# A change to a kernel

A Trainium2 kernel in Tile. Each change is traced through the code before it is run; then its result is given, and at the end why.

## The inputs

From the reference program:

~~~python
D_MODEL = 2048
BATCH = 1
SEQ = 1024
DEPTH = 1
PLE_DIM = 256
D_MIX = D_MODEL
D_GLA = D_MIX // 2
D_SB = D_MIX - D_GLA
GLA_HEADS = 4
GLA_DK = (D_GLA // 2) // GLA_HEADS
GLA_DV = D_GLA // GLA_HEADS
GLA_GATE_RANK = 16
GLA_TAU = 16.0
GLA_CHUNK = 64
SB_HEADS = 8
SB_DH = D_SB // SB_HEADS
SB_BLOCK = 128
EPS = 1e-6
GLA_QK = GLA_HEADS * GLA_DK
SPLITS = [GLA_QK, GLA_QK, D_GLA, D_GLA, GLA_GATE_RANK, D_SB, D_SB, D_SB, D_SB]
D_IN = sum(SPLITS)
kernel_name = "hybrid_gla_stickbreaking_parallel_heads"
_drawn_inputs = setup_inputs
def setup_inputs(seed: int = 0) -> dict:
    key = jax.random.key(seed)
    ks = jax.random.split(key, 12)
    f32 = jnp.float32
    x = jax.random.normal(ks[0], (BATCH, SEQ, D_MODEL), f32)
    p = jax.random.normal(ks[1], (DEPTH, BATCH, SEQ, PLE_DIM), f32)
    g_pre = 1.0 + 0.02 * jax.random.normal(ks[2], (DEPTH, D_MODEL), f32)
    w_in = jax.random.normal(ks[3], (DEPTH, D_MODEL, D_IN), f32) * D_MODEL ** -0.5
    w_a2 = jax.random.normal(ks[4], (DEPTH, GLA_GATE_RANK, GLA_QK), f32) * GLA_GATE_RANK ** -0.5
    b_a = 0.1 * jax.random.normal(ks[5], (DEPTH, GLA_QK), f32)
    g_gla_head = 1.0 + 0.02 * jax.random.normal(ks[6], (DEPTH, GLA_DV), f32)
    w_out = jax.random.normal(ks[7], (DEPTH, D_MIX, D_MODEL), f32) * D_MIX ** -0.5
    g_post = 1.0 + 0.02 * jax.random.normal(ks[8], (DEPTH, D_MODEL), f32)
    w_ple_gate = jax.random.normal(ks[9], (DEPTH, D_MODEL, D_MODEL), f32) * D_MODEL ** -0.5
    b_ple_gate = 0.02 * jax.random.normal(ks[10], (DEPTH, D_MODEL), f32)
    w_ple_proj = jax.random.normal(ks[11], (DEPTH, PLE_DIM, D_MODEL), f32) * PLE_DIM ** -0.5
    return {"x": x, "p": p, "g_pre": g_pre, "w_in": w_in, "w_a2": w_a2, "b_a": b_a,
            "g_gla_head": g_gla_head, "w_out": w_out, "g_post": g_post,
            "w_ple_gate": w_ple_gate, "b_ple_gate": b_ple_gate, "w_ple_proj": w_ple_proj}
def setup_inputs(seed=0):
    import zlib
    import numpy as np
    out = dict(_drawn_inputs(seed))
    spreads = {}
    factors = {}
    for name, (base, spread) in spreads.items():
        noise = np.random.default_rng([zlib.crc32(name.encode()), seed]).standard_normal(out[name].shape)
        drawn = base * np.exp(spread * noise) if base else spread * noise
        out[name] = __import__('jax').numpy.asarray(drawn.astype(out[name].dtype))
    for name, factor in factors.items():
        out[name] = (out[name] * factor).astype(out[name].dtype)
    return out
~~~

## The kernel

This version passes the check below.

~~~python
from collections import deque
import functools
import heapq
import itertools
import numpy as np
import concourse.bass as bass
from concourse import mybir
from concourse._compat import with_exitstack
F32 = mybir.dt.float32
F32R = mybir.dt.float32r
U8 = mybir.dt.uint8
U16 = mybir.dt.uint16
AF = mybir.ActivationFunctionType
ALU = mybir.AluOpType
P = 128
D = 2048
T = 1024
HT = 512
KT = D // P
HALVES = (0, 1)
GLA_HEADS = 4
SB_HEADS = 8
DK = 128
TAU = 16.0
EPS = 1e-6
PLE = 256
LEVELS = (64, 32, 16, 8, 4, 2, 1)
OFF_GQ, OFF_GK, OFF_GV, OFF_GG, OFF_LR = 0, 512, 1024, 2048, 3072
OFF_SQ, OFF_SK, OFF_SV, OFF_SG = 3088, 4112, 5136, 6160
def unit_offsets():
    offs = []
    for h in range(GLA_HEADS):
        offs += [OFF_GK + P * h, OFF_GQ + P * h, OFF_GV + 2 * P * h, OFF_GV + 2 * P * h + P]
    for h in range(SB_HEADS):
        offs += [OFF_SK + P * h, OFF_SQ + P * h, OFF_SV + P * h]
    offs += [OFF_GG + P * n for n in range(8)]
    offs += [OFF_SG + P * n for n in range(8)]
    return offs
N_UNITS = len(unit_offsets())
GATE0 = 40
EARLY_GATES = 4
LATE_SOLO = 2
SOLO = 3
RATE_GLA = 1.0
W0, W1, W2 = 3, 6, 1
RATE_SB = 0.9
W3 = 10
L1, L2, PERIOD = 6, 5, 5
D0, D1, D2 = 42, 10, 5
@with_exitstack
def layer(ctx, tc, xT, w_in, w_lr, w_a2, b_a, g_pre, g_head, w_out, g_post,
          w_g, b_g, w_p, pT, ident, masks, sel_in, out):
    nc = tc.nc
    V, A, G, PE = nc.vector, nc.scalar, nc.gpsimd, nc.tensor
    dma = nc.sync.dma_start
    dma2 = nc.sync.dma_start
    const = ctx.enter_context(tc.tile_pool(name="const", bufs=1))
    act = ctx.enter_context(tc.tile_pool(name="act", bufs=1))
    wpool = ctx.enter_context(tc.tile_pool(name="w", bufs=4))
    dram = ctx.enter_context(tc.tile_pool(name="dram", bufs=1, space=bass.MemoryType.DRAM))
    psum = ctx.enter_context(tc.tile_pool(name="psum", bufs=1, space=bass.MemoryType.PSUM))
    serial = [0]
    def nm(base):
        serial[0] += 1
        return f"{base}_{serial[0]}"
    def ps(tag):
        bufs = {"dn": 4, "z": 2, "t": 1, "o": 1}[tag]
        return psum.tile([P, HT], F32, tag=tag, name=nm(tag), bufs=bufs)
    def load_const(ap, dt=F32):
        t = const.tile(list(ap.shape), dt, name=nm("c"))
        dma(t, ap)
        return t
    def mm(o, lhsT, rhs, start, stop):
        PE.matmul(o, lhsT, rhs, start=start, stop=stop)
    def f(t):
        return t.bitcast(F32)
    A.preload_act_table_set("natural_log_exp_and_others")
    gpre_s = load_const(g_pre)
    ones_r = const.tile([P, P], F32R, name="ones_r")
    def split(hi, lo, src, eng=None):
        A.activation(hi, src, AF.Copy)
        (eng or V).tensor_tensor(lo, src, f(hi), op=ALU.subtract)
    def raw_tile():
        return wpool.tile([P, HT], F32, tag="raw", name=nm("raw"), bufs=2)
    new_raw = [raw_tile]
    turn_raw = [0]
    lo_eng = [V]
    def wload(src):
        n = src.shape[-1]
        with tc.high_priority(offset=700):
            raw = new_raw[turn_raw[0] % len(new_raw)]()
            turn_raw[0] += 1
            hi = wpool.tile([P, HT], F32R, tag="hi", name=nm("hi"))
            lo = wpool.tile([P, HT], F32R, tag="lo", name=nm("lo"))
            dma(raw[:, :n], src)
            split(hi[:, :n], lo[:, :n], raw[:, :n], lo_eng[turn_raw[0] % len(lo_eng)])
        return hi, lo
    def act_pair(hf, k):
        return (act.tile([P, HT], F32R, tag=f"h{hf}_{k}", name=nm("ah")),
                act.tile([P, HT], F32R, tag=f"l{hf}_{k}", name=nm("al")))
    def dense(wsrc, acts, halves, evac):
        out_ps = {hf: ps("dn") for hf in halves}
        for q in range(KT // 4):
            hi, lo = wload(wsrc[q])
            for kk in range(4):
                k = 4 * q + kk
                sl = slice(kk * P, (kk + 1) * P)
                for hf in halves:
                    ah, al = acts[hf][k]
                    mm(out_ps[hf], hi[:, sl], ah, k == 0, False)
                    mm(out_ps[hf], lo[:, sl], ah, False, False)
                    mm(out_ps[hf], hi[:, sl], al, False, k == KT - 1)
                if k < KT - 1:
                    step()
        for hf in halves:
            with tc.high_priority(offset=300):
                evac(hf, out_ps[hf])
        step()
    urgent, jobs = deque(), deque()
    rate = [0.0, 0.0]
    def advance(queue):
        while queue:
            if next(queue[0], None) is not None:
                return True
            queue.popleft()
        return False
    def step():
        advance(urgent)
        rate[0] += rate[1]
        while rate[0] >= 1.0:
            rate[0] -= 1.0
            advance(jobs)
    def column_sums(z, src, hi, lo):
        split(hi, lo, src)
        mm(z, ones_r, hi, True, False)
        mm(z, ones_r, lo, False, True)
    def rsqrt_mean(acc, n, dst, new):
        z = ps("z")
        column_sums(z, acc, new(F32R), new(F32R))
        a, y, t = new(), new(), new()
        V.tensor_scalar(a, z, 1.0 / n, EPS, op0=ALU.mult, op1=ALU.add)
        A.activation(y, a, AF.Ln)
        A.activation(y, y, AF.Exp, scale=-0.5)
        V.tensor_tensor(t, y, y, op=ALU.mult)
        V.tensor_tensor(t, t, a, op=ALU.mult)
        V.tensor_scalar(t, t, -0.5, 1.5, op0=ALU.mult, op1=ALU.add)
        V.tensor_tensor(dst, y, t, op=ALU.mult)
    def new_rstd(hf):
        return const.tile([P, HT], F32, tag=f"rstd{hf}", name=nm("rstd"))
    rstd = {}
    def U(n):
        return [w_in[n, q] for q in range(4)]
    x_act = {hf: [None] * KT for hf in HALVES}
    acc = {}
    lr_ps = {0: ps("t"), 1: ps("o")}
    first = [{hf: ps("dn") for hf in HALVES} for _ in range(2)]
    with tc.tile_pool(name="start", bufs=1) as sp:
        ones = sp.tile([P, P], F32, name="ones")
        V.memset(ones, 1.0)
        V.tensor_copy(ones_r, ones)
        warm = ps("z")
        for _ in range(14):
            mm(warm[:, :P], ones, ones, True, True)
        lr_raw = sp.tile([P, KT, 16], F32, name="lr_raw")
        lr_w = sp.tile([P, KT, 32], F32, name="lr_w")
        dma(lr_raw, w_lr)
        G.memset(lr_w, 0.0)
        V.tensor_tensor(lr_w[:, :, :16], lr_raw,
                        gpre_s.rearrange("p (k o) -> p k o", o=1).to_broadcast([P, KT, 16]), op=ALU.mult)
        raws = {hf: [] for hf in HALVES}
        for q in range(4):
            w = [wload(w_in[n, q]) for n in range(2)]
            for kk in range(4):
                k = 4 * q + kk
                sl = slice(kk * P, (kk + 1) * P)
                for hf in HALVES:
                    raw = sp.tile([P, HT], F32, tag="xraw", name=nm("xraw"), bufs=12)
                    dma(raw, xT[hf, k])
                    raws[hf].append(raw)
                    ah, al = act_pair(hf, k)
                    x_act[hf][k] = (ah, al)
                    A.activation(ah, raw, AF.Copy, scale=gpre_s[:, k:k + 1])
                    V.scalar_tensor_tensor(al, raw, gpre_s[:, k:k + 1], f(ah), op0=ALU.mult,
                                           op1=ALU.subtract)
                    sq = sp.tile([P, HT], F32, tag=f"sq{hf}", name=nm("sq"), bufs=2)
                    A.activation(sq, raw, AF.Square)
                    if k == 0:
                        acc[hf] = sq
                    else:
                        nxt = sp.tile([P, HT], F32, tag=f"acc{hf}", name=nm("acc"), bufs=2)
                        (V if hf == 0 else G).tensor_tensor(nxt, sq, acc[hf], op=ALU.add)
                        acc[hf] = nxt
                    for n in range(2):
                        mm(first[n][hf], w[n][0][:, sl], ah, k == 0, False)
                        mm(first[n][hf], w[n][1][:, sl], ah, False, False)
                        mm(first[n][hf], w[n][0][:, sl], al, False, k == KT - 1)
                    if kk == 3:
                        for g in range(4):
                            PE.matmul(lr_ps[hf][32 * g:32 * g + 32], lr_w[:, 4 * q + g], raws[hf][4 * q + g],
                                      start=q == 0, stop=q == 3, tile_position=(0, 32 * g))
        idn, gpost_s, bg_s, ba_s, ghead_s = (load_const(a) for a in (ident, g_post, b_g, b_a, g_head))
        with tc.high_priority(offset=1000):
            for hf in HALVES:
                rstd[hf] = new_rstd(hf)
                rsqrt_mean(acc[hf], D, rstd[hf],
                           lambda dt=F32: sp.tile([P, HT], dt, tag="rs", name=nm("rs"), bufs=3))
    o_d = [[dram.tile([P, HT], F32, name=f"o_d{n}_{hf}") for hf in HALVES] for n in range(KT)]
    og_d = [[dram.tile([P, HT], F32, name=f"og_d{n}_{hf}") for hf in HALVES] for n in range(KT)]
    with tc.tile_pool(name="att", bufs=1, reuse_waits="tile") as ap:
        BUFS = {"u": 12, "E": 2, "X": 2, "s": 2, "q": 1, "v": 1, "b": 1, "st": 2, "o": 1, "eb": 4}
        GLA_BUFS = {"a2": 1, "a2h": 1, "a2c": 1, "lr": 1, "kt": 1, "o2": 1, "mask": 1}
        SB_BUFS = {"E2": 2, "s2": 2}
        own = [tc.tile_pool(name="gla", bufs=1, reuse_waits="tile")]
        own.append(own[0].__enter__())
        def to_sb():
            own[0].__exit__(None, None, None)
            own[0] = tc.tile_pool(name="sb", bufs=1, reuse_waits="tile")
            own[1] = own[0].__enter__()
        def at(tag, shape=(P, HT), dt=F32):
            pool, bufs = (ap, BUFS[tag]) if tag in BUFS else (own[1], {**GLA_BUFS, **SB_BUFS}[tag])
            return pool.tile(list(shape), dt, tag=tag, name=nm(tag), bufs=bufs)
        lrT = at("lr", dt=F32R)
        mask_s = at("mask", (P, P + 512), U8)
        sel = at("E")
        dma(sel[:, :P + 2], sel_in)
        sel_r = at("X", (P, P), F32R)
        V.tensor_copy(sel_r, sel[:, :P])
        pick = const.tile([P, 2], F32, name="pick")
        V.tensor_copy(pick, sel[:, P:P + 2])
        mask_f = at("E")
        dma(mask_f, masks)
        V.tensor_copy(mask_s[:, P:], mask_f)
        V.tensor_copy(mask_s[:, :P], idn)
        def evac_plain(dst, scale=None):
            def go(hf, p):
                dst[hf] = at("u")
                if scale is None:
                    V.tensor_tensor(dst[hf], p, rstd[hf], op=ALU.mult)
                else:
                    V.scalar_tensor_tensor(dst[hf], p, scale, rstd[hf], op0=ALU.mult, op1=ALU.mult)
            return go
        def evac_turned(dst, parts):
            def go(hf, p):
                vt = at("v")
                V.tensor_tensor(vt, p, rstd[hf], op=ALU.mult)
                if parts == 1:
                    dst[hf] = at("u")
                else:
                    dst[hf] = (at("u", dt=F32R), at("u", dt=F32R))
                urgent.append(turn(vt, dst[hf], parts))
            return go
        def turn(vt, dst, parts):
            yield 1
            yield 1
            tp = ps("t")
            for c in range(4):
                PE.transpose(ch(tp, c), ch(vt, c), idn)
            if parts == 1:
                A.activation(dst, tp, AF.Copy)
            else:
                split(*dst, tp)
            yield 1
        def ch(t, c):
            return t[:, c * P:(c + 1) * P]
        def gla(h, kp, qp, vp):
            while urgent:
                yield 1
            a2, a2h, a2c = at("a2", (P, P)), at("a2h", (P, P), F32R), at("a2c", (P, P), F32R)
            dma2(a2, w_a2[:, h * P:(h + 1) * P])
            split(a2h, a2, a2)
            V.tensor_scalar(a2, a2, pick[:, 1:2], None, op0=ALU.mult)
            V.scalar_tensor_tensor(a2c, f(a2h), pick[:, 0:1], a2, op0=ALU.mult, op1=ALU.add)
            S = None
            for hf in HALVES:
                rows = slice(64 * hf, 64 * hf + 64)
                k, q = kp[hf], qp[hf]
                lg = ps("z")
                mm(lg, a2c[rows], lrT[rows], True, True)
                bias = ba_s[:, h:h + 1]
                b = at("b")
                V.tensor_scalar(b, lg, bias, 0.0, op0=ALU.add, op1=ALU.min)
                e = at("E")
                A.activation(e, lg, AF.Abs, bias=bias)
                A.activation(e, e, AF.Exp, scale=-1.0)
                A.activation(e, e, AF.Ln, bias=1.0)
                V.tensor_tensor(b, b, e, op=ALU.subtract)
                for c in range(4):
                    V.tensor_tensor_scan(ch(b, c), ch(b, c), ch(b, c), initial=0.0,
                                         op0=ALU.add, op1=ALU.bypass)
                sc = at("s")
                G.memset(sc, 0.0)
                qe = at("q")
                A.activation(qe, b, AF.Exp, scale=1.0 / TAU)
                b3 = b.rearrange("p (c t) -> p c t", c=4)
                eb = at("eb", (P, 4))
                V.tensor_copy(eb, qe[:, P - 1::P])
                ke = at("E")
                V.tensor_tensor(ke.rearrange("p (c t) -> p c t", c=4),
                                b3[:, :, P - 1:P].to_broadcast([P, 4, P]), b3, op=ALU.subtract)
                A.activation(ke, ke, AF.Exp, scale=1.0 / TAU)
                V.tensor_tensor(ke, ke, k, op=ALU.mult)
                G.tensor_tensor(qe, qe, q, op=ALU.mult)
                for _ in range(W0):
                    yield 1
                def cut(t, hl):
                    r = t.rearrange("p (n two h) -> p n two h", two=2, h=hl)
                    return r[:, :, 0, :], r[:, :, 1, :]
                def factors(hl):
                    n = HT // (2 * hl)
                    b_lo, b_hi = cut(b, hl)
                    ref = b_lo[:, :, hl - 1:hl].to_broadcast([P, n, hl])
                    e = at("E")
                    e_lo, e_hi = cut(e, hl)
                    V.tensor_tensor(e_lo, ref, b_lo, op=ALU.subtract)
                    V.tensor_tensor(e_hi, b_hi, ref, op=ALU.subtract)
                    A.activation(e, e, AF.Exp, scale=1.0 / TAU)
                    x = at("X")
                    x_lo, x_hi = cut(x, hl)
                    V.tensor_tensor(x_lo, e_lo, cut(k, hl)[0], op=ALU.mult)
                    V.tensor_tensor(x_hi, e_hi, cut(q, hl)[1], op=ALU.mult)
                    return x
                def upper(t, hl):
                    r = t.rearrange("p (c n two h) -> p c n two h", c=4, two=2, h=hl)
                    return r[:, :, :, 1, :]
                def mask(i, hl):
                    n = 64 // hl
                    m = mask_s[:, P + i * 64:P + (i + 1) * 64].rearrange("p (o n h) -> p o n h", o=1, h=hl)
                    return m.to_broadcast([P, 4, n, hl])
                def level(li, x):
                    hl = LEVELS[li]
                    z = ps("z")
                    n = P - hl
                    for c in range(4):
                        mm(z[:n, c * 64:(c + 1) * 64].rearrange("p (n h) -> p n h", h=hl), ch(x, c)[:, :n],
                           cut(ch(x, c), hl)[1], True, True)
                    V.copy_predicated(upper(sc[:n], hl), mask(li, hl)[:n],
                                      z[:n, :256].rearrange("p (c n h) -> p c n h", c=4, h=hl))
                def sums(src):
                    n = src.shape[-1]
                    hi, lo = at("X", dt=F32R), at("E", dt=F32R)
                    split(hi[:, :n], lo[:, :n], src)
                    return hi[:, :n], lo[:, :n]
                def add_up(hi, lo):
                    n = hi.shape[-1]
                    z = ps("z")
                    mm(z[:, :n], ones_r, hi, True, False)
                    mm(z[:, :n], ones_r, lo, False, True)
                    return z
                def prep_diag():
                    e = at("E")
                    V.tensor_tensor(e, k, q, op=ALU.mult)
                    return sums(e)
                def put_diag(x):
                    c4 = "p (c t) -> p c t"
                    V.copy_predicated(sc.rearrange(c4, c=4),
                                      mask_s[:, :P].rearrange(c4, c=1).to_broadcast([P, 4, P]),
                                      add_up(*x).rearrange(c4, c=4))
                def prep_one():
                    e = at("E", (P, 256))
                    b_lo, b_hi = (v[:, :, 0] for v in cut(b, 1))
                    V.tensor_tensor(e, b_hi, b_lo, op=ALU.subtract)
                    A.activation(e, e, AF.Exp, scale=1.0 / TAU)
                    V.tensor_tensor(e, e, cut(k, 1)[0][:, :, 0], op=ALU.mult)
                    V.tensor_tensor(e, e, cut(q, 1)[1][:, :, 0], op=ALU.mult)
                    return sums(e)
                def put_one(x):
                    z = add_up(*x)[:, :256].rearrange("p (c n h) -> p c n h", c=4, h=1)
                    V.copy_predicated(upper(sc, 1), mask(6, 1), z)
                def prep_two():
                    x_lo, x_hi = cut(factors(2), 2)
                    e = at("E")
                    e3 = e.rearrange("p (s n h) -> p s n h", s=2, h=2)
                    V.tensor_tensor(e3[:, 0], x_lo, x_hi, op=ALU.mult)
                    V.tensor_tensor(e3[:, 1], x_lo[:, :, ::-1], x_hi, op=ALU.mult)
                    return sums(e)
                def put_two(x):
                    z = add_up(*x).rearrange("p (s c n h) -> p s c n h", s=2, c=4, h=2)
                    V.copy_predicated(upper(sc, 2), mask(5, 2), z[:, 0])
                    V.copy_predicated(upper(sc, 2), mask(7, 2), z[:, 1])
                terms = [(prep_diag, put_diag)]
                for li in range(5):
                    terms.append((functools.partial(factors, LEVELS[li]), functools.partial(level, li)))
                terms += [(prep_two, put_two), (prep_one, put_one)]
                xs = [terms[0][0]()]
                for _ in range(W1):
                    yield 1
                tp = ps("t")
                for c in range(4):
                    PE.transpose(ch(tp, c), ch(ke, c), idn)
                ket = at("kt")
                A.activation(ket, tp, AF.Copy)
                for i in range(len(terms)):
                    if i + 1 < len(terms):
                        xs.append(terms[i + 1][0]())
                    for _ in range(W2 if i < 4 else 1):
                        yield 1
                    terms[i][1](xs[i])
                    yield 1
                ot = (at("o"), at("o2"))
                for pr in range(2):
                    op = ps("o").rearrange("p (v t) -> p v t", v=2)
                    for c in (2 * pr, 2 * pr + 1):
                        for dv in range(2):
                            reg = ch(op[:, dv], c % 2)
                            mm(reg, ch(vp[dv][hf], c), ch(sc, c), True, S is None)
                            if S is not None:
                                mm(reg, ch(S, dv), ch(qe, c), False, True)
                        if not (hf == 1 and c == 3):
                            ds = ps("t")
                            for dv in range(2):
                                mm(ch(ds, dv), ch(ket, c), ch(vp[dv][hf], c), True, True)
                            S1 = at("st", (P, 256))
                            if S is None:
                                A.activation(S1, ds[:, :256], AF.Copy)
                            else:
                                V.scalar_tensor_tensor(S1, S, eb[:, c:c + 1], ds[:, :256],
                                                       op0=ALU.mult, op1=ALU.add)
                            S = S1
                        yield 1
                    for dv in range(2):
                        A.activation(ot[dv][:, pr * 256:(pr + 1) * 256], op[:, dv], AF.Copy)
                sq = at("E")
                A.activation(sq, ot[0], AF.Square)
                sq2 = at("E")
                A.activation(sq2, ot[1], AF.Square)
                V.tensor_tensor(sq, sq, sq2, op=ALU.add)
                yield 1
                yield 1
                r = at("q")
                tags = iter("XEXEX")
                rsqrt_mean(sq, 256, r, lambda dt=F32: at(next(tags), dt=dt))
                for dv in range(2):
                    V.scalar_tensor_tensor(ot[dv], ot[dv], ghead_s[:, dv:dv + 1], r,
                                           op0=ALU.mult, op1=ALU.mult)
                    dma2(o_d[2 * h + dv][hf], ot[dv])
        def turn_by_dma(src, n, tag):
            pl = at("X", (P, 2 * n), U16)
            A.activation(pl.rearrange("p (two n) -> p two n", two=2),
                         src.bitcast(U16)[:, :2 * n].rearrange("p (n two) -> p two n", two=2), AF.Copy)
            tt = at(tag, (P, 2 * n), U16)
            nc.sync.dma_start(tt.rearrange("p (c t) -> p c t", t=P), pl, transpose=True)
            return tt.rearrange("p (two c t) -> p two c t", two=2, t=P)
        def sb():
            scale = float(P) ** -0.5
            tick = [0]
            later = []
            def pause(n):
                for _ in range(n):
                    tick[0] += 1
                    while later and later[0][0] <= tick[0]:
                        heapq.heappop(later)[2]()
                    yield 1
            def at_tick(t, fn):
                heapq.heappush(later, (tick[0] + t, len(order), fn))
                order.append(0)
            order = []
            items = [(hf, pr, c0) for hf in HALVES for pr in range(2)
                     for c0 in range(HT * hf, -1, -HT)]
            for h in range(SB_HEADS):
                while h not in sb_ready or (h == 0 and urgent):
                    yield from pause(1)
                kp, qp, vp = sb_ready.pop(h)
                if h == 0:
                    to_sb()
                kh, kl, qs, carry, accum = {}, {}, {}, {}, {}
                for hf, tag in ((0, "b"), (1, "q")):
                    kh[hf] = at(tag, dt=F32R)
                    kl[hf] = at("u", dt=F32R)
                    split(kh[hf], kl[hf], kp[hf])
                    yield from pause(1)
                def query(hf, qi):
                    if (hf, qi) not in qs and qi < 4:
                        t = at("st", (P, 256), F32R)
                        split(t[:, :P], t[:, P:], ch(qp[hf], qi))
                        qs[hf, qi] = t
                    return qs.get((hf, qi))
                def scores(hf, qi, c0):
                    S = (4 * hf + qi + 1) * P
                    n = min(S, c0 + HT) - c0
                    z = ps("z")
                    t, kf = query(hf, qi), c0 // HT
                    mm(z[:, :n], t[:, :P], kh[kf][:, :n], True, False)
                    mm(z[:, :n], t[:, :P], kl[kf][:, :n], False, False)
                    mm(z[:, :n], t[:, P:], kh[kf][:, :n], False, True)
                    query(hf, qi + 1)
                    kq = at("X", (P, HT + 1))
                    tag = "E2" if qi % 2 else "E"
                    sg = at(tag)
                    A.activation(kq[:, :n], z[:, :n], AF.Sigmoid, scale=-scale)
                    A.activation(sg[:, :n], z[:, :n], AF.Sigmoid, scale=scale)
                    if c0 == HT * hf:
                        G.memset(kq[:, n:n + 1], 1.0)
                        for t, fill in ((kq, 1.0), (sg, 0.0)):
                            G.affine_select(out=t[:, n - P:n], in_=t[:, n - P:n],
                                            pattern=[[-1, P]], compare_op=ALU.is_gt,
                                            fill=fill, base=0, channel_multiplier=1)
                    else:
                        V.tensor_copy(kq[:, n:n + 1], carry[qi])
                    rev = kq[:, 0:n][:, ::-1]
                    V.tensor_tensor_scan(rev, rev, rev, initial=kq[:, n:n + 1],
                                         op0=ALU.mult, op1=ALU.bypass)
                    if c0 > 0:
                        carry[qi] = at("eb", (P, 4))[:, 0:1]
                        V.tensor_copy(carry[qi], kq[:, 0:1])
                    V.tensor_tensor(sg[:, :n], sg[:, :n], kq[:, 1:n + 1], op=ALU.mult)
                    return turn_by_dma(sg, n, tag), n
                def turned(out, g, parts):
                    wt = at("v")
                    to = wt.bitcast(U16).rearrange("p (i j t two) -> p two i j t", i=2, j=2, two=2)
                    n = 0
                    for j, (w, wn) in enumerate(parts):
                        m = min(2, wn // P - 2 * g)
                        if m > 0:
                            V.tensor_copy(to[:, :, :m, j], w[:, :, 2 * g:2 * g + m])
                            n = max(n, 256 * (m - 1) + P * (j + 1))
                    wh, wl = at("s", dt=F32R), at("s2", dt=F32R)
                    split(wh[:, :n], wl[:, :n], wt[:, :n])
                    out.extend((wh, wl, n))
                def values(h, vp, accum, item, g, last, w):
                    hf, pr, c0 = item
                    if hf not in accum:
                        accum[hf] = ps("o")
                    op, (wh, wl, n) = accum[hf], w
                    for i in range(2):
                        m = min(256, n - 256 * i)
                        reg = op[:, pr * 256:pr * 256 + m]
                        c = 2 * g + i
                        vh, vl = (ch(x, c) for x in vp[c0 // HT])
                        wi = slice(256 * i, 256 * i + m)
                        begin = c0 == HT * hf and c == 0
                        mm(reg, vh, wh[:, wi], begin, False)
                        mm(reg, vl, wh[:, wi], False, False)
                        mm(reg, vh, wl[:, wi], False, last and i == 1)
                    if last and pr == 1:
                        ot = at("o")
                        o4 = ot.rearrange("p (a j t) -> p a j t", a=2, j=2)
                        a4 = op.rearrange("p (a j t) -> p a j t", a=2, j=2)
                        for j in range(2):
                            A.activation(o4[:, :, j], a4[:, :, 1 - j], AF.Copy)
                        dma2(o_d[8 + h][hf], ot)
                for item in items:
                    hf, pr, c0 = item
                    rows = [scores(hf, 2 * pr, c0)]
                    yield from pause(1)
                    rows.insert(0, scores(hf, 2 * pr + 1, c0))
                    groups = rows[0][1] // 256
                    for g in range(groups):
                        w = []
                        at_tick(L1 + 2 * g, functools.partial(turned, w, g, rows))
                        at_tick(L1 + L2 + 2 * g, functools.partial(
                            values, h, vp, accum, item, g, c0 == 0 and g == groups - 1, w))
                    yield from pause(PERIOD)
            while later:
                yield from pause(1)
        sb_ready = {}
        def low_rank(hf):
            rows, rest = slice(64 * hf, 64 * hf + 64), slice(64 * hf + 32, 64 * hf + 64)
            t, hi, lo = at("v"), at("s", dt=F32R), at("s", dt=F32R)
            V.tensor_tensor(t, lr_ps[hf], rstd[hf], op=ALU.mult)
            split(hi, lo, t)
            for _ in range(W3):
                yield 1
            z = ps("z")
            mm(z, sel_r, hi, True, False)
            mm(z, sel_r, lo, False, True)
            A.activation(lrT[rows], z[rows], AF.Copy)
            V.tensor_tensor(lrT[rest], z[rest], f(lrT[rest]), op=ALU.subtract)
        rate[1] = RATE_GLA
        heads = [[{}, {}, {}, {}] for _ in range(GLA_HEADS)] + [[{}, {}, {}] for _ in range(SB_HEADS)]
        flat = [(h, i) for h, g in enumerate(heads) for i in range(len(g))]
        for u, (h, i) in enumerate(flat):
            dst = heads[h][i]
            if i == 1 and h < GLA_HEADS:
                ev = evac_plain(dst, float(DK) ** -0.5)
            elif i >= 2:
                ev = evac_turned(dst, 1 if h < GLA_HEADS else 2)
            else:
                ev = evac_plain(dst)
            if u < 2:
                for hf in HALVES:
                    with tc.high_priority(offset=1500):
                        dst[hf] = at("u")
                        A.activation(dst[hf], first[u][hf], AF.Copy, scale=1.0 if u == 0 else float(DK) ** -0.5)
                for hf in HALVES:
                    with tc.high_priority(offset=600):
                        V.tensor_tensor(dst[hf], dst[hf], rstd[hf], op=ALU.mult)
                if u == 1:
                    urgent.extend(low_rank(hf) for hf in HALVES)
            else:
                dense(U(u), x_act, HALVES, ev)
            if i == len(heads[h]) - 1:
                if h < GLA_HEADS:
                    jobs.append(gla(h, heads[h][0], heads[h][1], heads[h][2:]))
                else:
                    sb_ready[h - GLA_HEADS] = heads[h]
                    if h == GLA_HEADS:
                        jobs.append(sb())
                    rate[1] = RATE_SB if h > GLA_HEADS else rate[1]
        def early_gate(n):
            def go(hf, p):
                gu, ol = at("u"), at("u")
                dma2(ol, o_d[n][hf])
                V.tensor_tensor(gu, p, rstd[hf], op=ALU.mult)
                V.tensor_tensor(ol, ol, gu, op=ALU.mult)
                A.activation(gu, gu, AF.Sigmoid)
                V.tensor_tensor(ol, ol, gu, op=ALU.mult)
                dma2(og_d[n][hf], ol)
            return go
        for n in range(EARLY_GATES):
            dense(U(GATE0 + n), x_act, HALVES, early_gate(n))
        while urgent or jobs:
            advance(urgent) or advance(jobs)
        own[0].__exit__(None, None, None)
    with tc.tile_pool(name="gates", bufs=1, reuse_waits="tile") as gp:
        oA = [None] * KT
        def evac_gate(n):
            def go(hf, p):
                gu = gp.tile([P, HT], F32, tag="gu", name=nm("gu"), bufs=2)
                gs = gp.tile([P, HT], F32, tag="gs", name=nm("gs"), bufs=2)
                ol = gp.tile([P, HT], F32, tag="ol", name=nm("ol"), bufs=2)
                dma2(ol, o_d[n][hf])
                V.tensor_tensor(gu, p, rstd[hf], op=ALU.mult)
                A.activation(gs, gu, AF.Sigmoid)
                V.tensor_tensor(ol, ol, gu, op=ALU.mult)
                if hf == 0:
                    o = gp.tile([P, HT], F32, name=f"oA{n}")
                    oA[n] = o
                else:
                    o = gp.tile([P, HT], F32, tag="oB", name=nm("oB"), bufs=2)
                V.tensor_tensor(o, gs, ol, op=ALU.mult)
                if hf == 1:
                    dma2(og_d[n][1], o)
            return go
        for n in range(EARLY_GATES, KT - LATE_SOLO):
            dense(U(GATE0 + n), x_act, HALVES, evac_gate(n))
        for n in range(EARLY_GATES):
            oA[n] = gp.tile([P, HT], F32, name=f"oA{n}")
            dma2(oA[n], og_d[n][0])
        for hf in HALVES:
            for n in range(KT - LATE_SOLO, KT):
                dense(U(GATE0 + n), x_act, (hf,), evac_gate(n))
        o_act = {hf: [None] * KT for hf in HALVES}
        for k in range(KT):
            o_act[0][k] = act_pair(0, k)
            split(*o_act[0][k], oA[k])
    with tc.tile_pool(name="mix", bufs=1, reuse_waits="tile") as mp:
        def mt(tag, bufs):
            return mp.tile([P, HT], F32, tag=tag, name=nm(tag), bufs=bufs)
        for k in range(KT):
            raw = mt("xr", 2)
            dma2(raw, og_d[k][1])
            o_act[1][k] = act_pair(1, k)
            split(*o_act[1][k], raw)
        h_act = {hf: [None] * KT for hf in HALVES}
        p_act = {hf: [] for hf in HALVES}
        def load_p(hf):
            for k in range(2):
                raw = mt("xr", 2)
                dma2(raw, pT[hf, k])
                hi = mp.tile([P, HT], F32R, tag="m", name=nm("ph"), bufs=KT)
                lo = mp.tile([P, HT], F32R, tag="m", name=nm("pl"), bufs=KT)
                split(hi, lo, raw)
                p_act[hf].append((hi, lo))
        def mixing(hf):
            m = [None] * KT
            state = []
            def evac(n):
                def go(hf, p):
                    m[n] = mt("m", KT)
                    A.activation(m[n], p, AF.Copy)
                    if not state:
                        state.append(mt("acc", 1))
                        A.activation(state[0], p, AF.Square)
                        return
                    sq = mt("sq", 2)
                    A.activation(sq, p, AF.Square)
                    V.tensor_tensor(state[0], sq, state[0], op=ALU.add)
                return go
            for n in range(KT):
                if (hf, n) == (0, 4):
                    new_raw[:] = [raw_tile, raw_tile, lambda: mt("raw2", 1)]
                dense([w_out[n, q] for q in range(4)], o_act, (hf,), evac(n))
            xr = []
            for k in range(KT):
                xr.append(act.tile([P, HT], F32, tag=f"l{hf}_{k}", name=nm("xr")))
                dma2(xr[k], xT[hf, k])
            r = new_rstd(hf)
            tags = iter(("sq", "tt", "tt", "sq", "sq"))
            def new(dt=F32):
                return mp.tile([P, HT], dt, tag=next(tags), name=nm("rs"), bufs=2)
            with tc.high_priority(offset=600):
                rsqrt_mean(state[0], D, r, new)
            for k in range(KT):
                t = m[k]
                V.scalar_tensor_tensor(t, t, gpost_s[:, k:k + 1], r, op0=ALU.mult, op1=ALU.mult)
                G.tensor_tensor(t, t, xr[k], op=ALU.add)
                h_act[hf][k] = act_pair(hf, k)
                split(*h_act[hf][k], t)
                if hf == 1 and k in (5, 9):
                    load_p(k // 9)
        for hf in HALVES:
            mixing(hf)
        done = {}
        def gated(n, hf, delay):
            wr = mp.tile([P, 256], F32, tag="wpr", name=nm("wpr"), bufs=2)
            wh = mp.tile([P, 256], F32R, tag="wph", name=nm("wph"), bufs=2)
            wl = mp.tile([P, 256], F32R, tag="wpl", name=nm("wpl"), bufs=2)
            with tc.high_priority(offset=400):
                dma2(wr, w_p[n])
                split(wh, wl, wr)
            for _ in range(delay):
                yield 1
            pw = ps("z")
            for k in range(2):
                sl = slice(k * P, (k + 1) * P)
                ah, al = p_act[hf][k]
                mm(pw, wh[:, sl], ah, k == 0, False)
                mm(pw, wl[:, sl], ah, False, False)
                mm(pw, wh[:, sl], al, False, k == 1)
            while (n, hf) not in done:
                yield 1
            p = done.pop((n, hf))
            g = mt("sq", 2)
            A.activation(g, p, AF.Sigmoid, bias=bg_s[:, n:n + 1])
            t = mt("tt", 2)
            V.tensor_tensor(t, pw, g, op=ALU.mult)
            hh, hl = h_act[hf][n]
            o = mt("xr", 2)
            V.tensor_tensor(o, f(hh), f(hl), op=ALU.add)
            V.tensor_tensor(o, o, t, op=ALU.add)
            dma2(out[hf, n], o)
            yield 1
        def last_unit(n, halves):
            for hf in halves:
                urgent.append(gated(n, hf, D0 if n == 0 and hf == 0 else D1 if len(halves) == 1 else D2))
            dense([w_g[n, q] for q in range(4)], h_act, halves,
                  lambda hf, p: done.__setitem__((n, hf), p))
        for n in range(KT):
            last_unit(n, (0,) if n < SOLO else HALVES)
        for n in range(SOLO):
            last_unit(n, (1,))
        while urgent:
            advance(urgent)
def units(w):
    n = w.shape[1] // P
    w = w.reshape(4, 4, P, n, P)
    return np.ascontiguousarray(w.transpose(3, 0, 2, 1, 4)).reshape(n, 4, P, 4 * P)
def columns(v):
    return np.ascontiguousarray(v.reshape(-1, P).T)
def kernel(x, p, g_pre, w_in, w_a2, b_a, g_gla_head, w_out, g_post, w_ple_gate, b_ple_gate,
           w_ple_proj):
    import concourse.bacc as bacc
    import concourse.tile as tile
    from concourse.bass_utils import run_bass_kernel_spmd
    def c(a):
        return np.ascontiguousarray(np.asarray(a))
    def tokens(a):
        k = a.shape[1] // P
        return c(a.T.reshape(k, P, 2, HT).transpose(2, 0, 1, 3))
    w = np.asarray(w_in)[0]
    wi = np.concatenate([w[:, o:o + P] for o in unit_offsets()], axis=1)
    a2 = np.asarray(w_a2)[0]
    a2 = np.concatenate([a2] * 8, axis=0)
    lvl = np.zeros((P, 8, 64), np.float32)
    j = np.arange(P)
    for li, hl in enumerate(LEVELS):
        m = ((j // (2 * hl))[:, None] == np.arange(64 // hl)[None, :]) & ((j % (2 * hl)) < hl)[:, None]
        lvl[:, li] = np.repeat(m, hl, axis=1)
    up = np.arange(64)
    lvl[:, 5] = j[:, None] == 4 * (up // 2) + up % 2
    lvl[:, 7] = j[:, None] == 4 * (up // 2) + 1 - up % 2
    eye = np.eye(P)
    ins = {
        "xT": tokens(np.asarray(x)[0]),
        "w_in": units(wi),
        "w_lr": c(w[:, OFF_LR:OFF_LR + 16].reshape(KT, P, 16).transpose(1, 0, 2)),
        "w_a2": c(a2),
        "b_a": columns(np.asarray(b_a)[0]),
        "g_pre": columns(np.asarray(g_pre)[0]),
        "g_head": columns(np.asarray(g_gla_head)[0]),
        "w_out": units(np.asarray(w_out)[0]),
        "g_post": columns(np.asarray(g_post)[0]),
        "w_g": units(np.asarray(w_ple_gate)[0]),
        "b_g": columns(np.asarray(b_ple_gate)[0]),
        "w_p": c(np.asarray(w_ple_proj)[0].reshape(2, P, KT, P).transpose(2, 1, 0, 3)).reshape(KT, P, 256),
        "pT": tokens(np.asarray(p)[0, 0]),
        "ident": eye.astype(np.float32),
        "masks": lvl.reshape(P, -1),
        "sel_in": np.concatenate([(j[:, None] % 16 == j % 16), j[:, None] % 32 < 16,
                                  j[:, None] % 32 >= 16], axis=1).astype(np.float32),
    }
    nc = bacc.Bacc("TRN2", target_bir_lowering=False, num_devices=1)
    args = {n: nc.dram_tensor(n, a.shape, mybir.dt.from_np(a.dtype), kind="ExternalInput").ap()
            for n, a in ins.items()}
    out = nc.dram_tensor("out", (2, KT, P, HT), F32, kind="ExternalOutput").ap()
    with tile.TileContext(nc) as tc:
        layer(tc, *args.values(), out)
    r = run_bass_kernel_spmd(nc, [ins], core_ids=[0])
    o = np.asarray(r.results[0]["out"])
    return np.ascontiguousarray(o.transpose(0, 3, 1, 2)).reshape(1, T, D)
~~~

## The check

Each version is built for the chip and then run in the instruction-level simulator with its race detector on. The run must end, and the outputs must be finite and agree with the reference within bounds. A version can fail by a data race, a semaphore race, a deadlock, NaN or inf, wrong values, a read of memory that it has not written, or a refusal by the build. The simulator fills memory that was never written with NaN and refuses most reads of bytes that still belong to an earlier tile. Tile gives a tile its slot at its first write; tiles of one tag take their slots in the order in which the code first writes them, while other ready work may be reordered; a deadlock over slots is found when the kernel is built.

## Change 1, to the kernel above

~~~diff
--- before.py
+++ after.py
@@ -45,6 +45,7 @@
 W0, W1, W2 = 3, 6, 1
 RATE_SB = 0.9
 W3 = 10
+V_MID, V_END, VW = ("o", "o"), ("v", "v"), 3
 L1, L2, PERIOD = 6, 5, 5
 D0, D1, D2 = 42, 10, 5
 @with_exitstack
@@ -249,16 +250,21 @@
                     dst[hf] = (at("u", dt=F32R), at("u", dt=F32R))
                 urgent.append(turn(vt, dst[hf], parts))
             return go
+        def turn_by_dma(src, n, mid, tag):
+            pl = at(mid, (P, 2 * n), U16)
+            A.activation(pl.rearrange("p (two n) -> p two n", two=2),
+                         src.bitcast(U16)[:, :2 * n].rearrange("p (n two) -> p two n", two=2), AF.Copy)
+            tt = at(tag, (P, 2 * n), U16)
+            nc.sync.dma_start(tt.rearrange("p (c t) -> p c t", t=P), pl, transpose=True)
+            return tt.rearrange("p (two c t) -> p two c t", two=2, t=P)
         def turn(vt, dst, parts):
-            yield 1
-            yield 1
-            tp = ps("t")
-            for c in range(4):
-                PE.transpose(ch(tp, c), ch(vt, c), idn)
-            if parts == 1:
-                A.activation(dst, tp, AF.Copy)
-            else:
-                split(*dst, tp)
+            w = turn_by_dma(vt, HT, V_MID[parts - 1], V_END[parts - 1])
+            for _ in range(VW):
+                yield 1
+            full = dst if parts == 1 else at("o")
+            V.tensor_copy(full.bitcast(U16).rearrange("p (c t two) -> p two c t", c=4, two=2), w)
+            if parts == 2:
+                split(*dst, full)
             yield 1
         def ch(t, c):
             return t[:, c * P:(c + 1) * P]
@@ -433,13 +439,6 @@
                     V.scalar_tensor_tensor(ot[dv], ot[dv], ghead_s[:, dv:dv + 1], r,
                                            op0=ALU.mult, op1=ALU.mult)
                     dma2(o_d[2 * h + dv][hf], ot[dv])
-        def turn_by_dma(src, n, tag):
-            pl = at("X", (P, 2 * n), U16)
-            A.activation(pl.rearrange("p (two n) -> p two n", two=2),
-                         src.bitcast(U16)[:, :2 * n].rearrange("p (n two) -> p two n", two=2), AF.Copy)
-            tt = at(tag, (P, 2 * n), U16)
-            nc.sync.dma_start(tt.rearrange("p (c t) -> p c t", t=P), pl, transpose=True)
-            return tt.rearrange("p (two c t) -> p two c t", two=2, t=P)
         def sb():
             scale = float(P) ** -0.5
             tick = [0]
@@ -503,7 +502,7 @@
                         carry[qi] = at("eb", (P, 4))[:, 0:1]
                         V.tensor_copy(carry[qi], kq[:, 0:1])
                     V.tensor_tensor(sg[:, :n], sg[:, :n], kq[:, 1:n + 1], op=ALU.mult)
-                    return turn_by_dma(sg, n, tag), n
+                    return turn_by_dma(sg, n, "X", tag), n
                 def turned(out, g, parts):
                     wt = at("v")
                     to = wt.bitcast(U16).rearrange("p (i j t two) -> p two i j t", i=2, j=2, two=2)
~~~

### Trace

1. The hunks in order.
- Constants: `V_MID = ("o","o")`, `V_END = ("v","v")`, `VW = 3`.
- `turn_by_dma` moves up and gains `mid`. `turn` drops `ps("t")` and four PE transposes. It now takes a u16 tile `pl` under tag "o", a u16 tile `tt` under tag "v", a transposing DMA on the sync queue, three yields, a VectorE copy into `dst` or a new "o" tile, and the split for `parts == 2`.
- The old `turn_by_dma` is removed.
- `scores` passes `"X"` as `mid`, the tag it used before.

2. Shapes and space. With `n = HT = 512`, `pl` and `tt` are `(128, 1024)` u16, 2048 bytes per partition. That equals a `(128, 512)` fp32 tile, so tags "o" and "v" do not grow. Both are in `BUFS` with one slot each: `"v": 1`, `"o": 1`. `at` therefore never reaches `own[1]` for them. PSUM use only falls.

3. Operands and data. ScalarE copies u16 from SBUF to SBUF, and values below 65536 are exact in its fp32 path. The DMA is issued from `nc.sync`, has a 2-byte dtype, 128 partitions and an SBUF destination, which meets the transpose constraints of the Trainium skill, page "DMA: Bandwidth & Descriptors". All transposes come from the same queue, so there is one stream.
`pl` holds the low halves in columns 0..511 and the high halves in 512..1023. `tt` is 8 blocks of 128, viewed as `two=2, c=4, t=128`. The copy writes `"p (c t two) -> p two c t"`, so element 128c+t gets both halves of block c transposed. This matches the old `PE.transpose(ch(tp, c), ch(vt, c))`. All 2048 bytes of `full` are written before `split` reads them. For a single turn the values are right.

4. Removed waits. The PE transposes were the only readers of `vt`, and they wrote into a PSUM tag. Now `vt` is read by the ScalarE copy into `pl`, and `tt` takes the same tag as `vt`. The one "v" slot must pass between `vt`, `tt` and the other "v" tiles in code order.

5. Code order in the first turned unit, `u = 2` (h = 0, i = 2, `parts = 1`). `dense` ends with:
`for hf in halves: evac(hf, out_ps[hf])`, then `step()`.
No `step()` lies between the two evacs. Each `go` runs `vt = at("v")`, `V.tensor_tensor(vt, p, rstd[hf])` and `urgent.append(turn(...))`. A generator body runs only when `advance` reaches it. The two `low_rank` generators need 20 yields and unit 2 has 15 steps before its evacs, so `low_rank(1)` is still at the head of the queue. Its `t = at("v")` was written and read by its split at step 11, before the yields. The traced order of "v" writes is therefore:
- vt0 (hf 0)
- vt1 (hf 1)
- tt0, by the DMA in `turn(vt0)`
- tt1, in `turn(vt1)` four advances later (three yields of `VW` and the final one).

6. Did the old code already hold two `vt` tiles on one slot? It did, and the chain was open. vt1's write waited for vt0's release, and vt0's readers were PE transposes into `ps("t")`, which needed no "v" slot. Then vt1 was written, read and released. This shows that Tile lets a write traced earlier wait for reads traced later, so the vt0/vt1 overlap alone is not a fault.

7. The new chain, slot by slot.
- vt0 takes "v".
- pl0 takes "o": `A.activation(pl..., src...)` reads vt0, which is then released.
- The next "v" tile in code order is vt1. It takes the slot ahead of tt0.
- vt1's only reader is the activation that writes pl1. `pl = at(mid, ...)` puts pl1 under "o", where pl0 is sitting.
- pl0's only reader is `nc.sync.dma_start(tt..., pl, transpose=True)`, whose destination is tt0 under "v".
- tt0 needs the "v" slot, which vt1 holds.

The loop closes: tt0 waits for the release of vt1, which waits for the write of pl1, which waits for the release of pl0, which waits for the DMA that writes tt0.

8. Can reordering open it? One way out would be tt0 taking "v" before vt1. Tiles of one tag are first written in the order the code writes them, and step 5 puts vt1 first. vt1's evac also runs under `tc.high_priority(offset=300)`, and its inputs are ready when vt0 is released. The other way would be pl1 taking "o" before pl0. Code order puts pl0 first, and pl1 needs vt1, which needs vt0 released by the write of pl0. A second slot in either tag would break the loop, but the `BUFS` line gives `"v": 1` and `"o": 1` and the diff leaves it alone. No schedule avoids the cycle.

9. Is "o" shared with anything else at `u = 2`? `gla(0)` joins `jobs` only after u = 3 (`i == len(heads[h]) - 1`), so its `ot = (at("o"), at("o2"))` comes later. The PSUM tag "o" of `ps("o")` belongs to a different pool. The cycle at u = 2 involves only the four tiles of step 7.

10. Later trips. Every unit with `i >= 2` calls `evac_turned` for both halves back to back: u = 3, 6, 7, 10, 11, 14, 15, and the SB value units u = 18, 21, up to 39. Each repeats vt0, vt1, tt0. For `parts = 2`, `full = at("o")` is written after pl0 and before pl1 in code order. It needs tt0 as its source, which lengthens the same cycle.

11. Remaining places. `gla` holds `ot[0]` on "o" across yields while turns ask for `pl` on that tag, and `turned` in `sb` writes `wt = at("v")` between turn tiles. These give further chances of slot cycles, all later than u = 2. A turn now costs four advances instead of three, so `dst[1]` is written later in the trace. `gla` starts with `while urgent: yield 1`, which covers it. `sb` checks `urgent` only for h = 0. The other heads read `vp` at least `L1 + L2 = 11` ticks later at rate 0.9, against eight advances for two turns, which leaves a margin. VectorE writing `dst` through a u16 view is a legal SBUF write, and for `parts = 2` the F32R pair still comes from `split`. The `scores` call behaves as before.

12. Weighing. Space, shapes and transposed values hold. The slot cycle among vt1, pl1, pl0 and tt0, on the single slots of "v" and "o", follows from the code order alone and arises at the first turned unit on every schedule. Slot deadlocks are found at build time, so no race or wrong value from a run can come first. The forecast is a deadlock reported while the kernel is scheduled.

Verdict before the run: it deadlocks (chance of passing: 4 in 100).

### Result

The version deadlocked.

~~~text
DeadlockException: Deadlock detected!
Tile a2_669_3088 (needed by I-3091, InstDMACopy from kernel.py::275) is waiting for a slot of tag 'a2' of pool 'gla' (bufs=1); all of that tag's slots are held by a2_474_2141.
Tile a2c_476_2143 (needed by I-2148, InstTensorScalarPtr from kernel.py::278) is waiting for a slot of tag 'a2c' of pool 'gla' (bufs=1); all of that tag's slots are held by a2c_281_1196.
Tile v_254_1030 (needed by I-1031, InstDmaTransposeAnt from kernel.py::258) is waiting for a slot of tag 'v' of pool 'att' (bufs=1); all of that tag's slots are held by v_242_976.
Tile o_258_1063 (needed by I-1064, InstActivation from kernel.py::255) is waiting for a slot of tag 'o' of pool 'att' (bufs=1); all of that tag's slots are held by o_253_1028.
Tile s_480_2162 (needed by I-2163, InstMemset from kernel.py::297) is waiting for a slot of tag 's' of pool 'att' (bufs=2); all of that tag's slots are held by s_285_1215, s_376_1668.
Tile dn_300_1296 (needed by I-1304, InstMatmult from kernel.py::75) is waiting for a slot of tag 'dn' of pool 'psum' (bufs=4); all of that tag's slots are held by dn_244_979, dn_245_980, dn_269_1126, dn_270_1127.
Tile hi_347_1533 (needed by I-1536, InstActivation from kernel.py::82) is waiting for a slot of tag 'hi' of pool 'w' (bufs=4); all of that tag's slots are held by hi_303_1299, hi_314_1360, hi_323_1416, hi_335_1479.
Tile raw_380_1685 (needed by I-1688, InstDMACopy from kernel.py::96) is waiting for a slot of tag 'raw' of pool 'w' (bufs=2); all of that tag's slots are held by raw_346_1532, raw_361_1602.
If the tiles on a line above must be live at the same time, raise bufs= for their tag or give some of them another tag.
  line 795, in kernel: with tile.TileContext(nc) as tc:
~~~

## Trying a fix

Step 7 already found this cycle. In the message v_254_1030 is tt0, waiting behind vt1, which is v_242_976; o_258_1063 is pl1, waiting behind pl0, which is o_253_1028. The repair must write vt1 only after tt0 has entered "v" and its reader is traced.

~~~diff
--- before.py
+++ after.py
@@ -243,11 +243,9 @@
         def evac_turned(dst, parts):
             def go(hf, p):
-                vt = at("v")
-                V.tensor_tensor(vt, p, rstd[hf], op=ALU.mult)
                 if parts == 1:
                     dst[hf] = at("u")
                 else:
                     dst[hf] = (at("u", dt=F32R), at("u", dt=F32R))
-                urgent.append(turn(vt, dst[hf], parts))
+                urgent.append(turn(hf, p, dst[hf], parts))
             return go
         def turn_by_dma(src, n, mid, tag):
@@ -258,5 +256,7 @@
             nc.sync.dma_start(tt.rearrange("p (c t) -> p c t", t=P), pl, transpose=True)
             return tt.rearrange("p (two c t) -> p two c t", two=2, t=P)
-        def turn(vt, dst, parts):
+        def turn(hf, p, dst, parts):
+            vt = at("v")
+            V.tensor_tensor(vt, p, rstd[hf], op=ALU.mult)
             w = turn_by_dma(vt, HT, V_MID[parts - 1], V_END[parts - 1])
             for _ in range(VW):
~~~

The order becomes vt0, pl0, tt0, copy, vt1, pl1, tt1, copy, so neither single slot waits on its own successor, and SBUF space is unchanged. PSUM "dn" tiles live longer, but both turns are traced before the next evacuation. The remaining risk is "u": at unit 21 the second value pair needs a slot that sb(0) frees, and the `scores` of item 6, which free one, do not need "o". A pass is likely. Chance of passing: 82 in 100.

The patched version passed the check.

The run confirms that deferring the second `vt` opens the loop; the "u" reasoning at unit 21 was not tested alone, and the patched version was not run on a chip. The patch cures the fault for the check. It gives up the multiply's `tc.high_priority(offset=300)` and, for the second half, the multiply's place before the first transpose. "The repair must write vt1 only after tt0" is too strong: moving `tt` to a tag other than "v" and "o" also opens the loop. The clause about the reader is too strong as well: as step 6 notes, a write may wait for a read that is traced later.

## Why change 1 failed

The check's own rule decides the case: tiles of one tag are first written in the order in which the code writes them, so no reordering lets the first `tt` pass the second `vt`. The original kernel also had two `vt` tiles on one slot. Their readers were PE transposes into `ps("t")`, which needed neither SBUF tag.

On a chip. The build stops while the instructions are being ordered, so no program exists and nothing reaches a chip.

The trace in hindsight. The forecast was right. Step 7 decided it, on the code order from step 5, and step 8 closed both reorderings.

The counts hold: 20 `low_rank` yields, 15 steps before the evacs, and four advances per turn. The first turn starts at advance 21 and the second at 25.

Step 11's further chances of slot cycles were not run apart from this one in the failing version. The patched version keeps `pl` and `full` on "o" and `tt` on "v", beside the `ot` tiles and the `wt` tiles, and it builds. Its simulator pass supports step 3's layout and step 11's margin for `vp`.

To carry over. When a deferred step gives its staging or result tile the tag of its own source, list that tag's first writes in code order. If later source tiles can fill the tag's slots before that tile is written, follow each holder's reader to the slot it needs and look for a loop.
